# A change to a kernel

A Trainium2 kernel in raw Bass. Each change is traced through the code before it is run; then its result is given, and at the end why.

## The inputs

From the reference program:

~~~python
D_MODEL = 2048
BATCH = 1
SEQ = 256
DEPTH = 1
MEM_LEN = 256
EPS = 1e-6
DN_HEADS = 8
DN_DK = 128
DN_DV = 128
DN_CONV = 4
DN_CHUNK = 64
SWA_HEADS = 8
SWA_KV_HEADS = 2
SWA_DH = 64
WINDOW = 128
SB_HEADS = 4
SB_DH = 128
SB_BLOCK = 128
X_HEADS = 4
X_DH = 128
D_FF = 4096
FFN_CONV = 3
N_BRANCH = 3
DN_QK_WIDTH = DN_HEADS * DN_DK
DN_WIDTH = DN_HEADS * DN_DV
SWA_WIDTH = SWA_HEADS * SWA_DH
SWA_KV_WIDTH = SWA_KV_HEADS * SWA_DH
SB_WIDTH = SB_HEADS * SB_DH
X_WIDTH = X_HEADS * X_DH
IN_SIZES = (2 * DN_QK_WIDTH + DN_WIDTH, DN_WIDTH, DN_HEADS, DN_HEADS, SWA_WIDTH, 2 * SWA_KV_WIDTH, 3 * SB_WIDTH, N_BRANCH * D_MODEL)
IN_COLS = sum(IN_SIZES)
N_MIXERS = 3
N_HEADS = 16
HEAD_DIM = D_MODEL // N_HEADS
D_FF_2 = 4 * D_MODEL
CONV_WIDTH = 31
MOBA_BLOCK = 256
MOBA_TOPK = 3
MOBA_Q_CHUNK = 16
FOX_Q_BLOCK = 128
NORM_EPS = 1e-6
NEG_INF = -1e30
LAYER_MIXERS = tuple(i % N_MIXERS for i in range(DEPTH))
N_CONV = LAYER_MIXERS.count(0)
N_MOBA = LAYER_MIXERS.count(1)
def setup_inputs(seed=0):
    out = dict(first_inputs(seed))
    for name, value in second_inputs(seed + 1).items():
        if name != "x":
            out[name + "_2"] = value
    return out
def setup_inputs(seed=0):
    import zlib
    import numpy as np
    out = dict(_drawn_inputs(seed))
    spreads = {}
    factors = {'norm_mix': 3.388,
     'dn_norm': 8.0,
     'swa_sinks': 29.897,
     'norm_xattn': 8.0,
     'norm_mem': 8.0,
     'norm_ffn': 3.843,
     'norm1_g_2': 4.765,
     'norm2_g_2': 3.184,
     'conv_b_in_2': 4.668,
     'conv_ln_g_2': 4.112,
     'conv_ln_b_2': 4.734,
     'conv_b_out_2': 3.021,
     'conv_dw_b_2': 7.448}
    for name, (base, spread) in spreads.items():
        noise = np.random.default_rng([zlib.crc32(name.encode()), seed]).standard_normal(out[name].shape)
        drawn = base * np.exp(spread * noise) if base else spread * noise
        out[name] = jnp.asarray(drawn.astype(out[name].dtype))
    for name, factor in factors.items():
        out[name] = (out[name] * factor).astype(out[name].dtype)
    return out
~~~

## The kernel

This version passes the check below. Parts that the changes do not touch are left out, as marked.

~~~python
from contextlib import ExitStack, contextmanager
import concourse.bass as bass
from concourse import mybir
ALU = mybir.AluOpType
ACT = mybir.ActivationFunctionType
F32 = mybir.dt.float32
F32R = mybir.dt.float32r
AX_X = mybir.AxisListType.X
P = 128
T = 256
TT = T // P
D = 2048
KT = D // P
CH = 512
# ... lines 15 to 26 left out
MLP = 8192
# ... lines 28 to 36 left out
MOD = 6 * D
MOD_W = 1536
MOD_B = MOD_W // P
MOD_G = MOD // MOD_W
def at(base, *loops):
    for register, step in loops:
# ... lines 43 to 48 left out
    def lay(self, name, sizes, times=1):
# ... lines 50 to 52 left out
    def spot(self, name, c, *loops):
        u, ch, sizes = self.start[name]
        return Spot(u + sum(sizes[:c]), ch + c, sizes[c], loops)
class Spot:
# ... lines 57 to 59 left out
        self.pair = chunk % 2
    def slot(self, k):
        return (self.unit + k) % SLOTS
    def units(self, k):
# ... lines 64 to 71 left out
    def step(self, ins):
        ins.then_inc(self.sem, 1)
        self.n += 1
        return self.n
    def wait(self, n=None):
# ... lines 77 to 86 left out
def build_program(nc, x, mem, w_in, dn_conv, dn_a_log, dn_dt_bias, dn_norm, norm_mix, swa_sinks, w_br_dn, w_br_swa,
# ... lines 88 to 109 left out
    MLP_Q = MLP // D
    MLP_U, MLP_C = 64, 8
    plan.unit += (MLP_Q - 1) * MLP_U
    plan.chunk += (MLP_Q - 1) * MLP_C
    spot = plan.spot
# ... lines 115 to 120 left out
    groups = [
# ... lines 122 to 136 left out
    with ExitStack() as ctx:
        def sb(name, shape, dt=F32, scope=ctx):
            return scope.enter_context(nc.sbuf_tensor(name, shape, dt))
        def sem(name):
            return ctx.enter_context(nc.semaphore(name))
# ... lines 142 to 145 left out
        x_hi = sb("x_hi", [P, KT, T], F32R)
        x_lo = sb("x_lo", [P, KT, T], F32R)
        y_hi = sb("y_hi", [P, KT, T], F32R)
        y_lo = sb("y_lo", [P, KT, T], F32R)
        ident = sb("ident", [P, P])
        ones = sb("ones", [P, P])
# ... lines 152 to 159 left out
        mod = sb("mod", [P, 6 * KT])
# ... lines 161 to 166 left out
        g_sum = sb("g_sum", [2 * DN_H, T])
        beta = sb("beta", [2 * DN_H, T])
# ... lines 169 to 178 stand in the diff
            z_t = sb("z_t", [P, GROUP, T], scope=s)
            work = sb("work", [P, 4, 1024], scope=s)
# ... lines 181 to 207 left out
        with ExitStack() as s:
            cr_k = sb("cr_k", [P, X_H, T], scope=s)
            cr_v = sb("cr_v", [P, TT, CH], scope=s)
            with ExitStack() as s1:
                norm_x2 = sb("norm_x2", [P, TT, D], scope=s1)
                norm_v2 = sb("norm_v2", [P, 2, 2, T], scope=s1)
                mem_in = sb("mem_in", [P, TT, D], scope=s1)
            with ExitStack() as s1:
                cr_q = sb("cr_q", [P, X_H, T], scope=s1)
                cr_s = sb("cr_s", [P, 8, T], scope=s1)
                cr_pt = sb("cr_pt", [P, 16, P], scope=s1)
                cr_o = sb("cr_o", [P, X_H, T], scope=s1)
            with ExitStack() as s1:
                pad2 = sb("pad2", [P, 4, FF_TAPS - 1 + T], scope=s1)
                ff_g = sb("ff_g", [P, 4, T], scope=s1)
# ... lines 223 to 232 stand in the diff
            with ExitStack() as s1:
                cv_a = sb("cv_a", [P, 4, T], scope=s1)
                cv_g = sb("cv_g", [P, 4, T], scope=s1)
                pad30 = sb("pad30", [P, 4, TAPS - 1 + T], scope=s1)
                cv = sb("cv", [P, KT, T], scope=s1)
                ln_m = sb("ln_m", [P, 2, T], scope=s1)
            with ExitStack() as s1:
                ml_r = sb("ml_r", [P, 4, T], scope=s1)
                ml_t = sb("ml_t", [P, TT, CH], scope=s1)
        sums = ctx.enter_context(nc.psum_tensor("sums", [P, 2, 2, CH], F32))
        small = ctx.enter_context(nc.psum_tensor("small", [P, 4, CH], F32))
        const_made = sem("const_made")
        const_ready = sem("const_ready")
        par_loaded = sem("par_loaded")
        vec_loaded = sem("vec_loaded")
        x_loaded = sem("x_loaded")
# ... lines 249 to 261 left out
        norm_squared = sem("norm_squared")
# ... lines 263 to 265 left out
        norm_turned = sem("norm_turned")
        norm_gained = sem("norm_gained")
        norm_split = sem("norm_split")
# ... lines 269 to 327 left out
        mod_kept = sem("mod_kept")
        final_ready = sem("final_ready")
        diag_made = sem("diag_made")
        diag_summed = sem("diag_summed")
        diag_kept = sem("diag_kept")
# ... lines 333 to 355 left out
        def load_chunk(sp, s, w, row, column, width=CH):
            n = UK * CH // width
            for k in range(s.size):
                src = unit_src(w, row + k * n * P, column, width)
                if s.unit + k >= SLOTS:
                    sp.wait_ge(lo_ready, s.units(k + 1 - SLOTS))
                sp.dma_start(raw[:, s.slot(k), :].rearrange("p (t n) -> p t n", n=width),
                             src).then_inc(raw_loaded[s.slot(k)], 16)
        def round_units(act, s, first, last):
            for k in range(first, last):
                act.wait_ge(raw_loaded[s.slot(k)], s.loads(k))
# ... lines 367 to 384 stand in the diff
                for t in range(n):
                    kt = k * n + t
                    end = kt == s.size * n - 1
                    for b in range(width // P) if turned else range(TT):
                        if turned:
                            o = sums[:, s.pair, b // 2, (b % 2) * T:(b % 2 + 1) * T]
                            wh, wl = hi[:, t, b * P:(b + 1) * P], lo[:, t, b * P:(b + 1) * P]
                            ah, al = a_hi[:, k0 + kt, :], a_lo[:, k0 + kt, :]
                            first = kt == 0 and b % 2 == 0
                            steps = [(wh, ah), (wh, al), (wl, ah)]
                        else:
                            o = sums[:, s.pair, b, 0:width]
                            ah, al = a_hi[:, k0 + kt, b * P:(b + 1) * P], a_lo[:, k0 + kt, b * P:(b + 1) * P]
                            first = kt == 0
                            steps = [(ah, hi[:, t, :]), (ah, lo[:, t, :]), (al, hi[:, t, :])]
                        for i, (l, r) in enumerate(steps):
                            mm = pe.matmul(o, l, r, start=first and i == 0, stop=end and i == 2, skip_group_check=True)
                mm.then_inc(unit_used, 1)
        def chunk_sums(s):
            return sums[:, s.pair, :, :].rearrange("p a n -> p (a n)").rearrange("p (b t) -> p b t", t=T)
        NG = KT // 2
        def rms_act(act, n, src, tmp):
            for t in range(TT):
                act.activation(tmp[:, t, :], src[:, t, :], ACT.Square,
                               accum_out=stat[:, 0, t:t + 1]).then_inc(norm_squared, 1)
            act.wait_ge(norm_mean, n + 1)
            act.activation(stat[:, 2, 0:TT], stat[:, 1, 0:TT], ACT.Sqrt).then_inc(norm_root, 1)
        def rms_dve(dve, own, n):
            dve.wait_ge(norm_squared, TT * (n + 1))
            dve.tensor_scalar(stat[:, 1, 0:TT], stat[:, 0, 0:TT], 1.0 / D, EPS, ALU.mult, ALU.add).then_inc(norm_mean, 1)
# ... lines 415 to 417 left out
        def norm_act(act, n, v, gain, shift=None):
            for g in range(NG):
                act.wait_ge(norm_turned, NG * n + g + 1)
                if g >= 2:
                    act.wait_ge(norm_split, NG * n + g - 1)
                for j in range(2):
                    kt = 2 * g + j
                    ps = small[:, g % 4, j * T:(j + 1) * T]
                    if shift is None:
                        ins = act.activation(v[:, g % 2, j, :], ps, ACT.Copy, scale=gain(kt))
                    else:
# ... lines 429 to 453 stand in the diff
        def soft_dve(dve, own, n, s_t, keys, sink, pt):
            own.step(dve.tensor_reduce(stat[:, 4, :], s_t[:, :, 0:keys], AX_X, ALU.max))
            own.wait()
            if sink is not None:
# ... lines 458 to 460 left out
            dve.tensor_tensor(s_t[:, :, 0:keys], s_t[:, :, 0:keys],
                              stat[:, 4, :].unsqueeze(2).to_broadcast([P, 8, keys]), ALU.subtract).then_inc(soft_max, 1)
# ... lines 463 to 471 left out
            dve.tensor_tensor(s_t[:, :, 0:keys], s_t[:, :, 0:keys],
                              stat[:, 7, :].unsqueeze(2).to_broadcast([P, 8, keys]), ALU.mult).then_inc(soft_prob, 1)
        def soft_act(act, n, s_t, keys, sink, pt, base):
# ... lines 475 to 479 left out
            for i in range(tiles // 4):
                act.wait_ge(soft_turned, base + i + 1)
                act.activation(pt[:, 4 * i:4 * i + 4, :].rearrange("p a b -> p (a b)"), small[:, i, :],
                               ACT.Copy).then_inc(soft_kept, 1)
# ... lines 484 to 497 left out
        def mod_unit(dve, m, kt, *loops):
            dve.wait_ge(mod_loaded[m % 2], at(16 * (m // 2 + 1), *[(r, 8 * n) for r, n in loops]))
            dve.wait_ge(mod_clear, at(m // 16 + 1, *[(r, n // 16) for r, n in loops]))
            if m > 0:
                dve.wait_ge(mod_used, at(m, *loops))
            c = cond[:, kt:kt + 1] if isinstance(kt, int) else cond[:, bass.ds(kt, 1)]
            dve.scalar_tensor_tensor(out=mod_acc[:, :], in0=mod_raw[:, m % 2, :], scalar=c, in1=mod_acc[:, :],
                                     op0=ALU.mult, op1=ALU.add).then_inc(mod_used, 1)
# ... lines 506 to 510 left out
        def mod_keep(dve, q, summed):
            dve.wait_ge(mod_summed, summed)
            dve.tensor_tensor(mod[:, bass.ds(q * MOD_B, MOD_B)], small[:, 3, 0:MOD_B],
                              parm_at("mod_b", q * MOD_B, MOD_B), ALU.add).then_inc(mod_kept, 1)
# ... lines 515 to 517 left out
        def multiply_kv(pe, s):
            pe.wait_ge(bank_read[s.pair], s.reads())
            width = 2 * P
            n = UK * CH // width
            for u in range(s.size):
                pe.wait_ge(lo_ready, s.units(u + 1))
                hi = w_hi[:, s.slot(u), :].rearrange("p (t n) -> p t n", n=width)
                lo = w_lo[:, s.slot(u), :].rearrange("p (t n) -> p t n", n=width)
                for t in range(n):
                    kt = u * n + t
                    end = kt == s.size * n - 1
# ... lines 529 to 533 left out
                    for b in range(TT):
                        c = slice(b * P, (b + 1) * P)
                        for i, (l, r) in enumerate(((x_hi[:, kt, c], wh), (x_hi[:, kt, c], wl), (x_lo[:, kt, c], wh))):
                            mm = pe.matmul(sums[:, s.pair, 1, c], l, r, start=kt == 0 and b == 0 and i == 0,
# ... lines 538 to 558 stand in the diff
        w_rn = work[:, 2:4, :].rearrange("p a n -> p (a n)")
        u0, nw = w_prod[:, 0:HP], w_prod[:, HP:]
# ... lines 561 to 569 left out
        def delta_act(act, own, g):
# ... lines 571 to 588 left out
            with act.Fori(0, LEVELS) as l:
                for c in range(TT):
                    act.wait_ge(sv_prod, l * 2 + (14 * g + c + 1))
                    act.activation(w_prod[:, c * HP:(c + 1) * HP], small[:, c, :], ACT.Copy).then_inc(sv_kept, 1)
            act.wait_ge(dn_step, 4 * g + 1)
            act.activation(u0, small[:, 0, :], ACT.Copy).then_inc(dn_step_kept, 1)
            act.wait_ge(dn_step, 4 * g + 2)
            act.activation(nw, small[:, 1, :], ACT.Copy, scale=-1.0).then_inc(dn_step_kept, 1)
# ... lines 597 to 605 left out
        def delta_dve(dve, own, g):
            dve.wait_ge(dn_rnorm, 2 * g + 1)
            qk = qkv[:, 0:8, :].rearrange("p a t -> p (a t)")
            dve.tensor_tensor(qk, qk, w_rn, ALU.mult).then_inc(dn_unit, 1)
            for x in (w_x, w_xt):
                dve.tensor_copy(x.rearrange("p (a b) -> p a b", b=P),
                                ident[:, :].unsqueeze(1).to_broadcast([P, 8, P])).then_inc(sv_done, 1)
# ... lines 613 to 627 left out
            dve.tensor_tensor(split_chunk(low_t[:, :, :]), split_chunk(low_t[:, :, :]), by_chunk(beta_b[:, :, :]),
                              ALU.mult).then_inc(dn_low, 1)
            dve.wait_ge(dn_qk, g + 1)
            dve.scalar_tensor_tensor(out=qk_t[:, :, :], in0=small[:, 0:2, :], scalar=DK ** -0.5, in1=decay[:, :, :],
                                     op0=ALU.mult, op1=ALU.mult).then_inc(dn_scores, 1)
# ... lines 633 to 757 left out
        def _(sp):
            for j, group in enumerate(groups):
                r = 0
# ... lines 761 to 767 stand in the diff
            sp.dma_start(a_log[0:DN_H, :], dn_a_log.rearrange("a n -> n a")).then_inc(vec_loaded, 16)
            load_chunk(sp, spot("ab", 0), w_in0, 0, C_AB, P)
            for g in range(2):
                for m in range(4):
                    load_chunk(sp, spot("delta", 4 * g + m), w_in0, 0, m * DN_W + g * CH)
# ... lines 773 to 776 left out
            with sp.Fori(0, 4) as i:
                L = (i, *MERGE_L)
# ... lines 779 to 790 left out
            with sp.Fori(0, 2) as f:
                L = (f, FFN_U, FFN_C)
# ... lines 793 to 804 left out
            with sp.Fori(0, MLP_Q) as q:
                L = (q, MLP_U, MLP_C)
# ... lines 807 to 812 left out
            for t in range(TT):
                sp.wait_ge(h_added, ADDED)
                sp.dma_start(out[0].rearrange("(t p) d -> t p d", p=P)[t], h[:, t, :]).then_inc(out_stored, 16)
            sp.wait_ge(out_stored, 16 * TT)
        @block.gpsimd
        def _(pool):
# ... lines 819 to 840 left out
            for l in range(LEVELS):
                half = 1 << l
# ... lines 843 to 853 left out
            def load_mod(q, kt, slot):
                row = kt * P if isinstance(kt, int) else bass.ds(kt * P, P)
                src = mod_w_2[0][row if not isinstance(row, int) else slice(row, row + P), bass.ds(q * MOD_W, MOD_W)]
                pool.dma_start(mod_raw[:, slot, :], src).then_inc(mod_loaded[slot], 16)
# ... lines 858 to 863 left out
            with pool.Fori(1, MOD_G) as q:
                with pool.Fori(0, KT // 2) as v:
                    for j in range(2):
                        pool.wait_ge(mod_used, at(j - 1, (q, KT), (v, 2)))
                        load_mod(q, v * 2 + j, j)
            pool.wait_ge(ff_split, 8)
            pool.wait_ge(mod_kept, MOD_G)
            pool.dma_start(final_b[:, :], norm_final.rearrange("(a n) -> a n", a=1).to_broadcast([P, D])).then_inc(wide_loaded, 16)
            pool.dma_start(bias_b[:, :], conv_b_out_2.to_broadcast([P, D])).then_inc(wide_loaded, 16)
        @block.scalar
        def _(act):
# ... lines 875 to 880 stand in the diff
                act.wait_ge(par_turned, j + 1)
                act.activation(par[:, col[group[0][0]]:col[group[0][0]] + n], small[:, j % 4, 0:n],
                               ACT.Copy).then_inc(par_kept, 1)
            act.wait_ge(par_kept, len(groups))
            act.activation(cond[:, :], parm("c", 0, KT), ACT.Silu).then_inc(cond_made, 1)
# ... lines 886 to 893 stand in the diff
            act.wait_ge(vec_loaded, 48)
            act.activation(a_exp[:, :], a_log[:, :], ACT.Exp)
            finished(s)
            act.activation(beta[:, :], sums[0:2 * DN_H, s.pair, 0, 0:T], ACT.Sigmoid)
            act.activation(work[0:2 * DN_H, 0, 0:T], sums[0:2 * DN_H, s.pair, 0, 0:T], ACT.Identity,
                           bias=dt_b[:, 0:1]).then_inc(bank_read[s.pair], 1)
# ... lines 900 to 902 left out
            act.activation(work[0:2 * DN_H, 1, 0:T], work[0:2 * DN_H, 1, 0:T], ACT.Ln, bias=1.0).then_inc(ab_log, 1)
            for g in range(2):
                for m in range(4):
# ... lines 906 to 908 left out
                    if m < 3:
                        if 3 * g + m:
                            act.wait_ge(tap_done, 4 * DN_TAPS * (3 * g + m))
                        act.activation(pad3[:, :, DN_TAPS - 1:], chunk_sums(s), ACT.Copy).then_inc(bank_read[s.pair], 1)
# ... lines 913 to 921 left out
            act.activation(win_q[:, :, :], chunk_sums(s), ACT.Copy, scale=WIN_DH ** -0.5).then_inc(bank_read[s.pair], 1)
# ... lines 923 to 926 left out
            act.activation(win_v[:, :, :].rearrange("p a b -> p (a b)"), sums[:, s.pair, 1, 0:T],
                           ACT.Copy).then_inc(bank_read[s.pair], 1)
            act.wait_ge(win_twice, 1)
            act.activation(win_k2[:, :, :], small[:, 0:2, 0:T], ACT.Copy).then_inc(win_twice_kept, 1)
            for n, (q, keys) in enumerate(((1, 2 * P), (0, P))):
                soft_act(act, n, soft_s, keys, sinks, soft_pt, 4 * n)
                act.wait_ge(heads_out, n + 1)
                act.activation(heads_o[:, :, q * P:(q + 1) * P], small[:, 0, :].rearrange("p (a b) -> p a b", b=P),
                               ACT.Copy).then_inc(heads_kept, 1)
            for m, (to, scale) in enumerate(((st_q, ST_DH ** -0.5), (st_k, 1.0))):
# ... lines 937 to 939 left out
                act.activation(to[:, :, :], chunk_sums(s), ACT.Copy, scale=scale).then_inc(bank_read[s.pair], 1)
# ... lines 941 to 943 left out
            act.activation(st_v[:, :, :], sums[:, s.pair, :, :], ACT.Copy).then_inc(bank_read[s.pair], 1)
# ... lines 945 to 947 left out
            act.activation(st_e[:, :, :], st_e[:, :, :], ACT.Ln, bias=1.0).then_inc(st_log, 1)
# ... lines 949 to 952 left out
            act.activation(heads_o[:, :, :], small[:, 0:2, :].rearrange("p a n -> p (a n)").rearrange("p (b t) -> p b t", t=T),
                           ACT.Copy).then_inc(heads_kept, 1)
            act.wait_ge(y_split, 4)
            with act.Fori(0, 4) as i:
                L = (i, *MERGE_L)
# ... lines 958 to 969 left out
            act.wait_ge(unit_used, spot("mem_kv", 0).unit)
# ... lines 971 to 977 left out
            act.activation(cr_k[:, :, :], chunk_sums(s), ACT.Copy).then_inc(bank_read[s.pair], 1)
# ... lines 979 to 981 left out
            act.activation(cr_v[:, :, :], sums[:, s.pair, :, :], ACT.Copy).then_inc(bank_read[s.pair], 1)
# ... lines 983 to 988 left out
            act.activation(cr_q[:, :, :], chunk_sums(s), ACT.Copy, scale=X_DH ** -0.5).then_inc(bank_read[s.pair], 1)
            soft_act(act, 2, cr_s, T, None, cr_pt, 6)
            act.wait_ge(heads_out, 4)
            act.activation(cr_o[:, :, :], small[:, 0:2, :].rearrange("p a n -> p (a n)").rearrange("p (b t) -> p b t", t=T),
                           ACT.Copy).then_inc(heads_kept, 1)
# ... lines 994 to 999 left out
            with act.Fori(0, 2) as f:
                L = (f, FFN_U, FFN_C)
                with act.Fori(0, 4) as i:
# ... lines 1003 to 1005 left out
                    act.activation(pad2[:, :, FF_TAPS - 1:], chunk_sums(s), ACT.Copy).then_inc(bank_read[s.pair], 1)
# ... lines 1007 to 1011 left out
                    act.activation(pad2[:, :, FF_TAPS - 1:], chunk_sums(s), ACT.Copy).then_inc(bank_read[s.pair], 1)
                with act.Fori(0, 2) as i:
                    for m in range(2):
                        s = spot("ffn_down", m, L, (i, 16, 2))
                        round_units(act, s, *ahead(s))
            L = (1, FFN_U, FFN_C)
# ... lines 1018 to 1027 stand in the diff
                finished(s)
                for b in range(4):
                    ins = act.activation(cv_a[:, b, :], chunk_sums(s)[:, b, :], ACT.Identity, bias=parm_at("b_in", i * 4 + b))
# ... lines 1031 to 1034 left out
                for b in range(4):
                    ins = act.activation(cv_g[:, b, :], chunk_sums(s)[:, b, :], ACT.Sigmoid,
                                         bias=parm_at("b_in", i * 4 + (KT + b)))
                ins.then_inc(bank_read[s.pair], 1)
            act.wait_ge(ln_sum, 1)
            act.activation(ln_m[:, 0, :], small[:, 0, 0:T], ACT.Copy, scale=1.0 / D).then_inc(ln_mean, 1)
# ... lines 1041 to 1054 left out
            with act.Fori(0, 2) as i:
                for m in range(2):
                    s = spot("conv_out", m, (i, 16, 2))
                    round_units(act, s, *ahead(s))
# ... lines 1059 to 1065 stand in the diff
                        s = spot("mlp_up", m, L, (i, 16, 2))
                        round_units(act, s, *ahead(s))
                        finished(s)
                        act.activation(ml_r[:, :, :], chunk_sums(s), ACT.Relu).then_inc(bank_read[s.pair], 1)
            def down(L, i, last):
                for m in range(2):
                    s = spot("mlp_down", m, L, (i, 16, 2))
                    round_units(act, s, *ahead(s, last and m == 1))
            with act.Fori(0, MLP_Q - 1) as q:
                L = (q, MLP_U, MLP_C)
# ... lines 1076 to 1078 left out
            L = (MLP_Q - 1, MLP_U, MLP_C)
# ... lines 1080 to 1083 left out
        def _(dve):
            own = Own(dve, dve_own)
            def finished(s):
                dve.wait_ge(unit_used, s.units(s.size))
            def add_sums(s, column):
                finished(s)
                c = h[:, :, column:column + CH] if isinstance(column, int) else h[:, :, bass.ds(column, CH)]
# ... lines 1091 to 1102 stand in the diff
            a, e = work[0:2 * DN_H, 0, 0:T], work[0:2 * DN_H, 1, 0:T]
            dve.wait_ge(bank_read[s.pair], s.reads(1))
            dve.scalar_tensor_tensor(out=e, in0=a, scalar=-1.0, in1=a, op0=ALU.mult, op1=ALU.max).then_inc(ab_abs, 1)
# ... lines 1106 to 1110 left out
            for c in range(TT):
                dve.tensor_tensor_scan(g_sum[:, c * P:(c + 1) * P], ones[0:2 * DN_H, :], a[:, c * P:(c + 1) * P], 0.0,
                                       ALU.mult, ALU.add).then_inc(ab_sum, 1)
# ... lines 1114 to 1163 left out
            with own.loop(4, 3) as i:
                L = (i, *MERGE_L)
                clear_mod()
# ... lines 1167 to 1176 stand in the diff
                    gs = spot("merge", m - 3, L)
                    dve.wait_ge(bank_read[gs.pair], gs.reads(1))
                    dve.tensor_tensor(gate[:, m - 3, :, :], chunk_sums(s), gate[:, m - 3, :, :],
                                      ALU.mult).then_inc(bank_read[s.pair], 1)
# ... lines 1181 to 1216 left out
            with own.loop(2, 8) as f:
                L = (f, FFN_U, FFN_C)
                clear_mod()
# ... lines 1220 to 1226 stand in the diff
                            for b in range(4):
                                o, u = to[:, b, :], pad2[:, b, j:j + T]
                                w = parm_at("ffn_conv", at(2 * FF // P * j + FF // P * m + b, (f, KT), (i, 4)))
                                if j == 0:
                                    ins = dve.tensor_scalar(o, u, w, None, ALU.mult)
                                else:
# ... lines 1233 to 1240 stand in the diff
                    own.wait()
                    own.step(dve.tensor_copy(y_hi[:, bass.ds(i * 4, 4), :], ff_v[:, :, :]))
                    own.wait()
                    dve.tensor_tensor(y_lo[:, bass.ds(i * 4, 4), :], ff_v[:, :, :],
                                      y_hi[:, bass.ds(i * 4, 4), :].bitcast(F32), ALU.subtract).then_inc(ff_split, 1)
                mod_keep(dve, at(4, (f, 2)), at(5, (f, 2)))
                clear_mod()
# ... lines 1248 to 1258 stand in the diff
                dve.scalar_tensor_tensor(out=h[:, t, :], in0=h[:, t, :], scalar=stat[:, 3, t:t + 1], in1=final_b[:, :],
                                         op0=ALU.mult, op1=ALU.mult).then_inc(final_ready, 1)
            dve.wait_ge(mod_kept, MOD_G)
            own.step(dve.scalar_tensor_tensor(out=eff[:, :], in0=mod[:, KT:2 * KT], scalar=1.0, in1=parm("n1", 0, KT),
                                              op0=ALU.add, op1=ALU.mult))
# ... lines 1264 to 1270 stand in the diff
                rest_units(dve, s, *ahead(s))
                dve.wait_ge(bank_read[s.pair], s.reads(1))
                s = spot("conv_in", 1, (i, 16, 2))
                rest_units(dve, s, *ahead(s))
                dve.wait_ge(bank_read[s.pair], s.reads(1))
                dve.tensor_tensor(pad30[:, :, TAPS - 1:], cv_a[:, :, :], cv_g[:, :, :], ALU.mult).then_inc(glu_done, 1)
# ... lines 1277 to 1289 left out
            for j in range(4):
                c = cv[:, 4 * j:4 * j + 4, :]
                dve.tensor_tensor(c, c, ln_m[:, 0:1, :].to_broadcast([P, 4, T]), ALU.subtract).then_inc(ln_centred, 1)
            dve.wait_ge(ln_rstd, 1)
            for j in range(4):
                c = cv[:, 4 * j:4 * j + 4, :]
                dve.tensor_tensor(c, c, ln_m[:, 1:2, :].to_broadcast([P, 4, T]), ALU.mult).then_inc(ln_normed, 1)
            for j in range(4):
                c = cv[:, 4 * j:4 * j + 4, :]
                dve.wait_ge(ln_silu, j + 1)
                own.step(dve.tensor_copy(y_hi[:, 4 * j:4 * j + 4, :], c))
                own.wait()
# ... lines 1302 to 1308 stand in the diff
                    rest_units(dve, s, *ahead(s))
                    finished(s)
                    c = bass.ds(at(m * CH, (i, 2 * CH)), CH)
                    wide = (P, TT, CH)
# ... lines 1313 to 1319 stand in the diff
                                              op0=ALU.add, op1=ALU.mult))
# ... lines 1321 to 1328 stand in the diff
                        s = spot("mlp_up", m, L, (i, 16, 2))
                        rest_units(dve, s, *ahead(s))
                        dve.wait_ge(bank_read[s.pair], s.reads(1))
                        own.step(dve.tensor_tensor(ml_r[:, :, :], ml_r[:, :, :], ml_r[:, :, :], ALU.mult))
                        own.wait()
                        y = bass.ds(i * 8 + 4 * m, 4)
                        own.step(dve.tensor_copy(y_hi[:, y, :], ml_r[:, :, :]))
                        own.wait()
                        dve.tensor_tensor(y_lo[:, y, :], ml_r[:, :, :], y_hi[:, y, :].bitcast(F32),
                                          ALU.subtract).then_inc(ml_split, 1)
            def down(L, i, last):
                for m in range(2):
                    s = spot("mlp_down", m, L, (i, 16, 2))
# ... lines 1342 to 1348 stand in the diff
            with own.loop(MLP_Q - 1, 8) as q:
                L = (q, MLP_U, MLP_C)
                up(L)
                with dve.Fori(0, 2) as i:
                    down(L, i, False)
            L = (MLP_Q - 1, MLP_U, MLP_C)
# ... lines 1355 to 1358 left out
        def _(pe):
            pe.wait_ge(const_ready, 1)
            pe.wait_ge(par_loaded, 16 * n_par_loads)
            for j, group in enumerate(groups):
                n = sum(a.shape[0] for _, a in group)
                if j >= 4:
# ... lines 1365 to 1372 stand in the diff
                    ins = pe.transpose(small[:, 0, 32 * a + 16 * c:32 * a + 16 * (c + 1)], rows16[:, c * P:(c + 1) * P],
                                       ident[0:2 * DN_H, 0:2 * DN_H])
# ... lines 1375 to 1434 left out
            with pe.Fori(0, 4) as i:
                L = (i, *MERGE_L)
                for m in range(3):
                    multiply(pe, spot("merge", m, L), x_hi, x_lo, True)
                for m, k0 in ((3, 0), (4, 8), (5, 12)):
                    multiply(pe, spot("merge", m, L), y_hi, y_lo, True, k0=k0)
                mod_sum(pe, at(KT, (i, KT)))
            pe.wait_ge(merged, 4)
            with pe.Fori(0, 2) as i:
# ... lines 1444 to 1454 stand in the diff
                for q in range(TT):
                    ins = pe.matmul(small[:, b, q * T:(q + 1) * T], cr_q[:, b, q * P:(q + 1) * P], cr_k[:, b, :],
# ... lines 1457 to 1465 left out
                                        start=k == 0, stop=k == 1, skip_group_check=True)
            ins.then_inc(heads_out, 1)
# ... lines 1468 to 1477 stand in the diff
                with pe.Fori(0, 2) as i:
                    pe.wait_ge(ff_split, at(4, (f, 4)))
# ... lines 1480 to 1489 stand in the diff
            for kt in range(KT):
                ins = pe.matmul(small[:, 0, 0:T], ones[:, :], cv[:, kt, :], start=kt == 0, stop=kt == KT - 1)
            ins.then_inc(ln_sum, 1)
            for j in range(4):
                pe.wait_ge(ln_square, j + 1)
                for b in range(4):
                    ins = pe.matmul(small[:, 1, 0:T], ones[:, :], (cv_a, cv_g)[j % 2][:, b, :],
                                    start=j == 0 and b == 0, stop=j == 3 and b == 3)
                ins.then_inc(ln_var, 1)
            pe.wait_ge(cv_split, 4)
# ... lines 1500 to 1516 stand in the diff
        'mlp_w2_2', 'conv_w_in_2', 'conv_b_in_2', 'conv_dw_w_2', 'conv_dw_b_2', 'conv_ln_g_2', 'conv_ln_b_2',
# ... lines 1518 to 1532 left out
~~~

## The check

Each version is built for the chip and then run in the instruction-level simulator with its race detector on. The run must end, and the outputs must be finite and agree with the reference within bounds. A version can fail by a data race, a semaphore race, a deadlock, NaN or inf, wrong values, a read of memory that it has not written, or a refusal by the build. The simulator fills memory that was never written with NaN and refuses most reads of bytes that still belong to an earlier tile.

## Change 1, to the kernel above

~~~diff
--- before.py
+++ after.py
@@ -169,10 +169,9 @@
         stat = sb("stat", [P, 8, 8])
         eps_col = sb("eps_col", [P, 1])
         with ExitStack() as s:
-            rows_in = sb("rows_in", [P, len(groups), P], scope=s)
-        with ExitStack() as s:
             norm_x = sb("norm_x", [P, TT, D], scope=s)
             norm_v = sb("norm_v", [P, 2, 2, T], scope=s)
+            rows_in = sb("rows_in", [P, len(groups), P], scope=s)
         with ExitStack() as s:
             pad3 = sb("pad3", [P, GROUP, DN_TAPS - 1 + T], scope=s)
             qkv = sb("qkv", [P, 3 * GROUP, T], scope=s)
@@ -223,10 +222,10 @@
                 ff_v = sb("ff_v", [P, 4, T], scope=s1)
         mods.close()
         with ExitStack() as s:
-            gate_b = sb("gate_b", [P, D], scope=s)
+            gate_b = sb("gate_b", [P, 2, D], scope=s)
             bias_b = sb("bias_b", [P, D], scope=s)
-            diag = sb("diag", [P, 4, P], scope=s)
             with ExitStack() as s1:
+                diag = sb("diag", [P, KT, P], scope=s1)
                 norm_x3 = sb("norm_x3", [P, TT, D], scope=s1)
                 norm_v3 = sb("norm_v3", [P, 2, 2, T], scope=s1)
                 final_b = sb("final_b", [P, D], scope=s1)
@@ -367,18 +366,23 @@
                 if s.unit + k >= SLOTS:
                     act.wait_ge(unit_used, s.units(k + 1 - SLOTS))
                 act.activation(w_hi[:, s.slot(k), :], raw[:, s.slot(k), :], ACT.Copy).then_inc(hi_ready, 1)
-        def rest_units(dve, s, first, last):
+        def rest_units(dve, s, first, last, between=None, times=0):
             for k in range(first, last):
                 dve.wait_ge(hi_ready, s.units(k + 1))
                 dve.tensor_tensor(w_lo[:, s.slot(k), :], raw[:, s.slot(k), :], w_hi[:, s.slot(k), :].bitcast(F32),
                                   ALU.subtract).then_inc(lo_ready, 1)
+                n, of = k - first, last - first
+                for j in range(n * times // of, (n + 1) * times // of):
+                    between(j)
         def ahead(s, last=False):
             return SLOTS, s.size + (0 if last else SLOTS)
-        def multiply(pe, s, a_hi, a_lo, turned, width=CH, k0=0):
+        def multiply(pe, s, a_hi, a_lo, turned, width=CH, k0=0, before=None):
             if s.chunk >= 2:
                 pe.wait_ge(bank_read[s.pair], s.reads())
             n = UK * CH // width
             for k in range(s.size):
+                if before is not None:
+                    before(k * n, (k + 1) * n)
                 pe.wait_ge(lo_ready, s.units(k + 1))
                 hi = w_hi[:, s.slot(k), :].rearrange("p (t n) -> p t n", n=width)
                 lo = w_lo[:, s.slot(k), :].rearrange("p (t n) -> p t n", n=width)
@@ -429,25 +433,34 @@
                         ins = act.activation(v[:, g % 2, j, :], ps, ACT.Identity, scale=gain(kt), bias=shift(kt))
                 ins.then_inc(norm_gained, 1)
         def norm_dve(dve, own, n, src, tmp, v, a_hi, a_lo):
+            scale_rows(dve, src, tmp)
+            split_channels(dve, own, n, v, a_hi, a_lo)
+        def scale_rows(dve, src, tmp):
             for t in range(TT):
                 dve.tensor_scalar(tmp[:, t, :], src[:, t, :], stat[:, 3, t:t + 1], None, ALU.mult).then_inc(norm_scaled, 1)
+        def split_channels(dve, own, n, v, a_hi, a_lo):
             for g in range(NG):
                 dve.wait_ge(norm_gained, NG * n + g + 1)
                 own.step(dve.tensor_copy(a_hi[:, 2 * g:2 * g + 2, :], v[:, g % 2, :, :]))
                 own.wait()
                 dve.tensor_tensor(a_lo[:, 2 * g:2 * g + 2, :], v[:, g % 2, :, :],
                                   a_hi[:, 2 * g:2 * g + 2, :].bitcast(F32), ALU.subtract).then_inc(norm_split, 1)
-        def norm_pe(pe, n, tmp):
+        def norm_pe(pe, n, tmp, s, a_hi, a_lo, turned, width=CH):
+            def turn(first, last):
+                for g in range(first, last):
+                    if g >= 4:
+                        pe.wait_ge(norm_gained, NG * n + g - 3)
+                    for j in range(2):
+                        for t in range(TT):
+                            ins = pe.transpose(small[:, g % 4, j * T + t * P:j * T + (t + 1) * P],
+                                               tmp[:, t, (2 * g + j) * P:(2 * g + j + 1) * P], ident[:, :])
+                    ins.then_inc(norm_turned, 1)
+            def before(tile, end):
+                turn(min(tile // 2 + 4, NG), min(end // 2 + 4, NG))
+                pe.wait_ge(norm_split, NG * n + end // 2)
             pe.wait_ge(norm_scaled, TT * (n + 1))
-            for g in range(NG):
-                if g >= 4:
-                    pe.wait_ge(norm_gained, NG * n + g - 3)
-                for j in range(2):
-                    for t in range(TT):
-                        ins = pe.transpose(small[:, g % 4, j * T + t * P:j * T + (t + 1) * P],
-                                           tmp[:, t, (2 * g + j) * P:(2 * g + j + 1) * P], ident[:, :])
-                ins.then_inc(norm_turned, 1)
-            pe.wait_ge(norm_split, NG * (n + 1))
+            turn(0, 4)
+            multiply(pe, s, a_hi, a_lo, turned, width, before=before)
         def win_scores(b, keys):
             at_ = (4 * (b % 2) + b // 2) * keys
             return small[:, at_ // CH, at_ % CH:at_ % CH + keys]
@@ -538,21 +551,22 @@
                                            stop=end and i == 2, skip_group_check=True)
                 mm.then_inc(unit_used, 1)
         def wide_dve(dve, n, blk):
+            if n:
+                dve.wait_ge(diag_summed, 4 * n)
+            m = mod[:, blk * KT:(blk + 1) * KT].unsqueeze(2).to_broadcast([P, KT, P])
+            dve.tensor_tensor(diag[:, :, :], ident[:, :].unsqueeze(1).to_broadcast([P, KT, P]), m,
+                              ALU.mult).then_inc(diag_made, 1)
+        def wide_pe(pe, n):
+            pe.wait_ge(diag_made, n + 1)
             for j in range(4):
-                if n or j:
-                    dve.wait_ge(diag_summed, 4 * n + j)
-                m = mod[:, blk * KT + 4 * j:blk * KT + 4 * j + 4].unsqueeze(2).to_broadcast([P, 4, P])
-                dve.tensor_tensor(diag[:, :, :], ident[:, :].unsqueeze(1).to_broadcast([P, 4, P]), m,
-                                  ALU.mult).then_inc(diag_made, 1)
-        def wide_pe(pe, n):
-            for j in range(4):
-                pe.wait_ge(diag_made, 4 * n + j + 1)
-                pe.matmul(small[:, j, :], ones[:, :], diag[:, :, :].rearrange("p a b -> p (a b)"), start=True,
-                          stop=True).then_inc(diag_summed, 1)
+                if n:
+                    pe.wait_ge(diag_kept, j + 1)
+                pe.matmul(small[:, j, :], ones[:, :], diag[:, 4 * j:4 * j + 4, :].rearrange("p a b -> p (a b)"),
+                          start=True, stop=True).then_inc(diag_summed, 1)
         def wide_act(act, n):
             for j in range(4):
                 act.wait_ge(diag_summed, 4 * n + j + 1)
-                act.activation(gate_b[:, j * CH:(j + 1) * CH], small[:, j, :], ACT.Copy, bias=1.0).then_inc(diag_kept, 1)
+                act.activation(gate_b[:, n, j * CH:(j + 1) * CH], small[:, j, :], ACT.Copy, bias=1.0).then_inc(diag_kept, 1)
         HP = GROUP * P
         w_x, w_xt, w_off, w_prod = (work[:, i, :] for i in range(4))
         w_sq = work[:, 0:2, :].rearrange("p a n -> p (a n)")
@@ -761,7 +775,6 @@
                 for _, a in group:
                     sp.dma_start(rows_in[r:r + a.shape[0], j, :], a).then_inc(par_loaded, 16)
                     r += a.shape[0]
-            sp.dma_start(h[:, :, :], x[0].rearrange("(t p) d -> p t d", p=P)).then_inc(x_loaded, 16)
             sp.dma_start(sinks[:, :], swa_sinks.to_broadcast([P, WIN_H])).then_inc(vec_loaded, 16)
             sp.wait_ge(const_made, 1)
             sp.dma_start(dt_b[0:DN_H, :], dn_dt_bias.rearrange("a n -> n a")).then_inc(vec_loaded, 16)
@@ -875,6 +888,9 @@
             own = Own(act, act_own)
             def finished(s, more=0):
                 act.wait_ge(unit_used, s.units(s.size))
+            act.dma_start(h[:, :, :], x[0].rearrange("(t p) d -> p t d", p=P)).then_inc(x_loaded, 16)
+            act.wait_ge(x_loaded, 16)
+            rms_act(act, 0, h, norm_x)
             act.wait_ge(const_ready, 1)
             for j, group in enumerate(groups):
                 n = sum(a.shape[0] for _, a in group)
@@ -886,8 +902,6 @@
             round_units(act, spot("ab", 0), 0, 2)
             round_units(act, spot("delta", 0), 0, 2)
             act.wait_ge(eps_made, 1)
-            act.wait_ge(x_loaded, 16)
-            rms_act(act, 0, h, norm_x)
             norm_act(act, 0, norm_v, lambda kt: parm("mix", kt))
             s = spot("ab", 0)
             round_units(act, s, *ahead(s))
@@ -1018,10 +1032,11 @@
             added(act, spot("ffn_down", 0, L, (1, 16, 2)), spot("ffn_down", 1, L, (1, 16, 2)))
             act.wait_ge(mod_kept, MOD_G)
             rms_act(act, 4, h, norm_x3)
+            for n in range(2):
+                wide_act(act, n)
             act.wait_ge(final_ready, TT)
             rms_act(act, 5, h, norm_x3)
             norm_act(act, 4, norm_v3, lambda kt: eff[:, kt:kt + 1], lambda kt: mod[:, kt:kt + 1])
-            wide_act(act, 0)
             with act.Fori(0, 4) as i:
                 s = spot("conv_in", 0, (i, 16, 2))
                 round_units(act, s, *ahead(s))
@@ -1059,7 +1074,6 @@
             act.wait_ge(h_added, 4)
             rms_act(act, 6, h, norm_x3)
             norm_act(act, 5, norm_v3, lambda kt: eff[:, kt:kt + 1], lambda kt: mod[:, 3 * KT + kt:3 * KT + kt + 1])
-            wide_act(act, 1)
             def up(L):
                 with act.Fori(0, 2) as i:
                     for m in range(2):
@@ -1091,12 +1105,13 @@
                 dve.tensor_tensor(c, sums[:, s.pair, :, :], c, ALU.add).then_inc(bank_read[s.pair], 1)
             def clear_mod():
                 dve.memset(mod_acc[:, :], 0.0).then_inc(mod_clear, 1)
-            rest_units(dve, spot("ab", 0), 0, 2)
-            rest_units(dve, spot("delta", 0), 0, 2)
             dve.memset(eps_col[:, :], EPS).then_inc(eps_made, 1)
             dve.wait_ge(x_loaded, 16)
             rms_dve(dve, own, 0)
-            norm_dve(dve, own, 0, h, norm_x, norm_v, x_hi, x_lo)
+            scale_rows(dve, h, norm_x)
+            rest_units(dve, spot("ab", 0), 0, 2)
+            rest_units(dve, spot("delta", 0), 0, 2)
+            split_channels(dve, own, 0, norm_v, x_hi, x_lo)
             own.step(dve.memset(pad3[:, :, 0:DN_TAPS - 1], 0.0))
             s = spot("ab", 0)
             rest_units(dve, s, *ahead(s))
@@ -1167,10 +1182,8 @@
                 kt = 0
                 for m, units in enumerate((5, 5, 4, 2, 0, 0)):
                     s = spot("merge", m, L)
-                    rest_units(dve, s, *ahead(s))
-                    for _ in range(units):
-                        mod_unit(dve, kt, kt, (i, KT))
-                        kt += 1
+                    rest_units(dve, s, *ahead(s), lambda j: mod_unit(dve, kt + j, kt + j, (i, KT)), units)
+                    kt += units
                     if m < 3:
                         continue
                     finished(s)
@@ -1220,7 +1233,8 @@
                 with own.loop(4, 2) as i:
                     for m, to in enumerate((ff_g, ff_v)):
                         s = spot("ffn_up", m, L, (i, 16, 2))
-                        rest_units(dve, s, *ahead(s))
+                        rest_units(dve, s, *ahead(s), lambda j: mod_unit(dve, 4 * KT + 2 * m + j, i * 4 + (2 * m + j),
+                                                                         (f, 2 * KT), (i, 4)), 2)
                         dve.wait_ge(bank_read[s.pair], s.reads(1))
                         base = TAPS_DN + 4 * FF_TAPS * m
                         for j in range(FF_TAPS):
@@ -1233,8 +1247,6 @@
                                     dve.wait_ge(tap_done, at(base + 4 * (j - 1) + b + 1, (f, 32 * FF_TAPS), (i, 8 * FF_TAPS)))
                                     ins = dve.scalar_tensor_tensor(out=o, in0=u, scalar=w, in1=o, op0=ALU.mult, op1=ALU.add)
                                 ins.then_inc(tap_done, 1)
-                        for k in range((0, 3)[m], (3, 4)[m]):
-                            mod_unit(dve, 4 * KT + k, i * 4 + k, (f, 2 * KT), (i, 4))
                     dve.wait_ge(tap_done, at(TAPS_DN + 8 * FF_TAPS, (f, 32 * FF_TAPS), (i, 8 * FF_TAPS)))
                     dve.wait_ge(silu_done, at(1, (f, 4), (i, 1)))
                     own.step(dve.tensor_tensor(ff_v[:, :, :], ff_v[:, :, :], ff_g[:, :, :], ALU.mult))
@@ -1248,11 +1260,13 @@
                 with dve.Fori(0, 2) as i:
                     for m in range(2):
                         s = spot("ffn_down", m, L, (i, 16, 2))
-                        rest_units(dve, s, *ahead(s))
-                        for k in range(4 * m, 4 * m + 4):
-                            mod_unit(dve, 5 * KT + k, i * 8 + k, (f, 2 * KT), (i, 8))
+                        rest_units(dve, s, *ahead(s), lambda j: mod_unit(dve, 5 * KT + 4 * m + j, i * 8 + (4 * m + j),
+                                                                         (f, 2 * KT), (i, 8)), 4)
                         add_sums(s, at(m * CH, (i, 2 * CH)))
                 mod_keep(dve, at(5, (f, 2)), at(6, (f, 2)))
+            dve.wait_ge(mod_kept, MOD_G)
+            wide_dve(dve, 0, 2)
+            wide_dve(dve, 1, 5)
             rms_dve(dve, own, 4)
             dve.wait_ge(wide_loaded, 32)
             for t in range(TT):
@@ -1264,7 +1278,6 @@
             dve.wait_ge(final_ready, TT)
             rms_dve(dve, own, 5)
             norm_dve(dve, own, 4, h, norm_x3, norm_v3, x_hi, x_lo)
-            wide_dve(dve, 0, 2)
             own.step(dve.memset(pad30[:, :, 0:TAPS - 1], 0.0))
             with dve.Fori(0, 4) as i:
                 s = spot("conv_in", 0, (i, 16, 2))
@@ -1302,7 +1315,7 @@
                 dve.tensor_tensor(y_lo[:, 4 * j:4 * j + 4, :], c, y_hi[:, 4 * j:4 * j + 4, :].bitcast(F32),
                                   ALU.subtract).then_inc(cv_split, 1)
             tmp = cv_a[:, :, :].rearrange("p a b -> p (a b)").rearrange("p (t n) -> p t n", n=CH)
-            dve.wait_ge(diag_kept, 4)
+            dve.wait_ge(diag_kept, 8)
             with own.loop(2, 2) as i:
                 for m in range(2):
                     s = spot("conv_out", m, (i, 16, 2))
@@ -1313,7 +1326,7 @@
                     dve.tensor_tensor(tmp, sums[:, s.pair, :, :], bias_b[:, c].unsqueeze(1).to_broadcast(wide),
                                       ALU.add).then_inc(bank_read[s.pair], 1)
                     dve.wait_ge(bank_read[s.pair], s.reads(1))
-                    own.step(dve.tensor_tensor(tmp, tmp, gate_b[:, c].unsqueeze(1).to_broadcast(wide), ALU.mult))
+                    own.step(dve.tensor_tensor(tmp, tmp, gate_b[:, 0, c].unsqueeze(1).to_broadcast(wide), ALU.mult))
                     own.wait()
                     dve.tensor_tensor(h[:, :, c], h[:, :, c], tmp, ALU.add).then_inc(h_added, 1)
             own.step(dve.scalar_tensor_tensor(out=eff[:, :], in0=mod[:, 4 * KT:5 * KT], scalar=1.0, in1=parm("n2", 0, KT),
@@ -1321,8 +1334,6 @@
             dve.wait_ge(h_added, 4)
             rms_dve(dve, own, 6)
             norm_dve(dve, own, 5, h, norm_x3, norm_v3, x_hi, x_lo)
-            wide_dve(dve, 1, 5)
-            dve.wait_ge(diag_kept, 8)
             def up(L):
                 with own.loop(2, 4) as i:
                     for m in range(2):
@@ -1342,7 +1353,7 @@
                     rest_units(dve, s, *ahead(s, last and m == 1))
                     finished(s)
                     c = bass.ds(at(m * CH, (i, 2 * CH)), CH)
-                    dve.tensor_tensor(ml_t[:, :, :], sums[:, s.pair, :, :], gate_b[:, c].unsqueeze(1).to_broadcast((P, TT, CH)),
+                    dve.tensor_tensor(ml_t[:, :, :], sums[:, s.pair, :, :], gate_b[:, 1, c].unsqueeze(1).to_broadcast((P, TT, CH)),
                                       ALU.mult).then_inc(bank_read[s.pair], 1)
                     dve.wait_ge(bank_read[s.pair], s.reads(1))
                     dve.tensor_tensor(h[:, :, c], h[:, :, c], ml_t[:, :, :], ALU.add).then_inc(h_added, 1)
@@ -1365,8 +1376,7 @@
                     pe.wait_ge(par_kept, j - 3)
                 pe.transpose(small[:, j % 4, 0:n], rows_in[0:n, j, :], ident[0:n, 0:n]).then_inc(par_turned, 1)
             pe.wait_ge(par_kept, len(groups))
-            norm_pe(pe, 0, norm_x)
-            multiply(pe, spot("ab", 0), x_hi, x_lo, True, P)
+            norm_pe(pe, 0, norm_x, spot("ab", 0), x_hi, x_lo, True, P)
             pe.wait_ge(ab_sum, TT)
             for a, rows16 in enumerate((g_sum, beta)):
                 for c in range(TT):
@@ -1444,11 +1454,9 @@
                 for m in range(2):
                     multiply(pe, spot("mix_out", m, (i, 16, 2)), m_hi, m_lo, False)
             pe.wait_ge(mod_kept, 4)
-            norm_pe(pe, 1, norm_x2)
-            multiply(pe, spot("mem_kv", 0), y_hi, y_lo, True)
+            norm_pe(pe, 1, norm_x2, spot("mem_kv", 0), y_hi, y_lo, True)
             multiply(pe, spot("mem_kv", 1), y_hi, y_lo, False)
-            norm_pe(pe, 2, norm_x2)
-            multiply(pe, spot("cross_q", 0), x_hi, x_lo, True)
+            norm_pe(pe, 2, norm_x2, spot("cross_q", 0), x_hi, x_lo, True)
             for s in (spot("mem_kv", 0), spot("mem_kv", 1), spot("cross_q", 0)):
                 pe.wait_ge(bank_read[s.pair], s.reads(1))
             for b in range(X_H):
@@ -1468,10 +1476,9 @@
             pe.wait_ge(y_split, 5)
             for m in range(4):
                 multiply(pe, spot("cross_out", m), y_hi, y_lo, False)
-            norm_pe(pe, 3, norm_x2)
-            with pe.Fori(0, 2) as f:
+            def half(f, first):
                 L = (f, FFN_U, FFN_C)
-                with pe.Fori(0, 4) as i:
+                with pe.Fori(first, 4) as i:
                     for m in range(2):
                         multiply(pe, spot("ffn_up", m, L, (i, 16, 2)), x_hi, x_lo, True)
                 mod_sum(pe, at(5 * KT, (f, 2 * KT)))
@@ -1480,10 +1487,17 @@
                     for m in range(2):
                         multiply(pe, spot("ffn_down", m, L, (i, 16, 2)), y_hi, y_lo, False)
                 mod_sum(pe, at(6 * KT, (f, 2 * KT)))
+            norm_pe(pe, 3, norm_x2, spot("ffn_up", 0), x_hi, x_lo, True)
+            multiply(pe, spot("ffn_up", 1), x_hi, x_lo, True)
+            half(0, 1)
+            half(1, 0)
             pe.wait_ge(mod_kept, MOD_G)
-            norm_pe(pe, 4, norm_x3)
-            wide_pe(pe, 0)
-            with pe.Fori(0, 4) as i:
+            for n in range(2):
+                wide_pe(pe, n)
+            pe.wait_ge(diag_kept, 8)
+            norm_pe(pe, 4, norm_x3, spot("conv_in", 0), x_hi, x_lo, True)
+            multiply(pe, spot("conv_in", 1), x_hi, x_lo, True)
+            with pe.Fori(1, 4) as i:
                 for m in range(2):
                     multiply(pe, spot("conv_in", m, (i, 16, 2)), x_hi, x_lo, True)
             pe.wait_ge(cv_tap, 4 * 4 * TAPS)
@@ -1500,17 +1514,24 @@
             with pe.Fori(0, 2) as i:
                 for m in range(2):
                     multiply(pe, spot("conv_out", m, (i, 16, 2)), y_hi, y_lo, False)
-            norm_pe(pe, 5, norm_x3)
-            wide_pe(pe, 1)
-            with pe.Fori(0, MLP_Q) as q:
-                L = (q, MLP_U, MLP_C)
-                with pe.Fori(0, 2) as i:
-                    for m in range(2):
-                        multiply(pe, spot("mlp_up", m, L, (i, 16, 2)), x_hi, x_lo, True)
+            def up(L, i):
+                for m in range(2):
+                    multiply(pe, spot("mlp_up", m, L, (i, 16, 2)), x_hi, x_lo, True)
+            def down(L, q):
                 with pe.Fori(0, 2) as i:
                     pe.wait_ge(ml_split, at(4, (q, 4)))
                     for m in range(2):
                         multiply(pe, spot("mlp_down", m, L, (i, 16, 2)), y_hi, y_lo, False)
+            norm_pe(pe, 5, norm_x3, spot("mlp_up", 0), x_hi, x_lo, True)
+            multiply(pe, spot("mlp_up", 1), x_hi, x_lo, True)
+            L = (0, MLP_U, MLP_C)
+            up(L, 1)
+            down(L, 0)
+            with pe.Fori(1, MLP_Q) as q:
+                L = (q, MLP_U, MLP_C)
+                with pe.Fori(0, 2) as i:
+                    up(L, i)
+                down(L, q)
 _INS = ['x', 'mem', 'w_in', 'dn_conv', 'dn_a_log', 'dn_dt_bias', 'dn_norm', 'norm_mix', 'swa_sinks', 'w_br_dn',
         'w_br_swa', 'w_br_sb', 'w_o', 'norm_xattn', 'norm_mem', 'w_xq', 'w_xkv', 'w_xo', 'norm_ffn', 'w_up',
         'ffn_conv', 'w_down', 'norm_final', 'c_2', 'norm1_g_2', 'norm2_g_2', 'mod_w_2', 'mod_b_2', 'mlp_w1_2',
~~~

### Trace

1. Hunks in order.
- `rows_in` moves into the scope of `norm_x`/`norm_v`. `gate_b` becomes `[P, 2, D]`. `diag` becomes `[P, KT, P]` and moves into the `norm_x3` scope.
- `rest_units` gets `between, times`; `multiply` gets `before`.
- `norm_dve` is split into `scale_rows` and `split_channels`. `norm_pe` interleaves its transposes with the first chunk's matmuls (`small` banks 0 to 3, `norm_turned`, `norm_split`).
- `wide_dve`/`wide_pe`/`wide_act` use one product per gate, with `diag_made`, `diag_summed`, `diag_kept`.
- The `x` load moves from SP to ACT, and `rms_act(0)` comes before the parameters.
- DVE runs both `wide` calls before the final norm, ACT both after its `rms_act(4)`; DVE reorders its start; the `mod_unit` calls move into `rest_units`.
- PE peels the first chunks of ffn, conv_in and mlp, through `half`, `up` and `down`.

2. `norm_x` is now written while `rows_in` is still being loaded. Can they share bytes? Both are entered in one `ExitStack`, so they are disjoint. The `pad3` scope reuses both, but ACT writes `pad3` only after the `ab` chunk, DVE's `pad3` memset follows all `norm_gained` of norm 0, hence PE's transposes of `norm_x`, and PE's last read of `rows_in` precedes `par_kept`, which ACT itself produces. No overlap in time there.

3. Start-up cycle. ACT issues the `h` DMA, waits `x_loaded` 16, squares twice (`norm_squared` 2), then waits `norm_mean` 1. DVE does the `eps_col` memset, waits `x_loaded`, then `norm_squared` 2, and increments `norm_mean`. Neither side needs `const_ready` first. Then DVE's `scale_rows` overwrites `norm_x` after both squares, and its `rest_units` waits `hi_ready`, which ACT gives after the parameter loop. PE serves that loop from `rows_in`, waiting only on the constants and `par_loaded`. The pool lines that make the constants are left out; nothing printed writes `norm_x` from there.

4. `norm_pe` for `ab`. The pre-rounding of two `ab` units and two `delta` units, with `ahead` starting at `SLOTS`, gives SLOTS = 4. Chunks of 8 units over 16 tiles give UK = 2, so width 128 has n = 8 and 2 units. `turn(0, 4)` fills banks 0 to 3. `before(0, 8)` calls `turn(4, 8)`: g = 4 waits `norm_gained` 1, g = 7 waits 4; then it waits `norm_split` 4. `before(8, 16)` turns nothing and waits `norm_split` 8. The tiles read, 0 to 7 and then 8 to 15, are exactly those split. Each bank is rewritten only once ACT has read its previous group.

5. Width 512: n = 2, 8 units. k = 0 turns g = 4 and waits `norm_split` 8n+1; k = 3 turns g = 7; k = 4 to 7 turn none; k = 7 waits 8n+8. Can this deadlock? Group 7 is turned only after units 0, 1 and 2 are multiplied, while ACT and DVE stay in their norm loops until group 7. Units 0 to 3 must therefore already be in `lo_ready`. `ahead(s)` returns `SLOTS, s.size + SLOTS`, so by the end of the previous chunk's pass the next four are prepared. Their waits `units(k + 1 - SLOTS)` need only the units of earlier chunks, which PE multiplies before the norm. That holds for norms 3, 4 and 5 from printed calls. The ACT and DVE lines around mem_kv and cross_q are left out; the unit scheme itself is continuous.

6. Do DVE's writes to `a_hi` race with the running matmuls? DVE writes tiles 2g and 2g+1, while PE reads only tiles up to the waited split. Older reads of the same buffer precede the first transposes in PE order, and the Trainium skill's TensorE page has matmuls starting and completing in program order. `norm_gained`, which DVE waits, derives from those transposes.

7. Wide gates. DVE waits `mod_kept` 8 (4 merges plus 2·2 in ffn = MOD_G), makes `diag`, and for n = 1 waits `diag_summed` 4. PE for n = 0 sums into banks 0 to 3; for n = 1 it waits `diag_made` 2 and `diag_kept` j+1 before bank j. ACT runs `rms_act(4)` first, needing `norm_mean` from DVE after `wide_dve(1)`; that needs only PE's n = 0 sums, which need no ACT step. ACT then drains 8 banks. PE waits `diag_kept` 8 before norm 4's transposes. No cycle and no bank meeting.

8. Operands: `diag[:, 4*j:4*j+4, :]` is 512 columns, one bank. `gate_b[:, n, ...]` is written for both n, and read as `[:, 0, c]` after `diag_kept` 8 and as `[:, 1, c]` later on the same engine. `mod` blocks 2 and 5 are complete by then.

9. Reused bytes after `mods.close()`. The scope now has `gate_b` 16 KiB, `bias_b` 8, then `diag` 8, `norm_x3` 16, `norm_v3` 4, `final_b` 8: 60 KiB. The earlier phase holds `cr_k`, `cr_v`, `norm_x2`, `norm_v2`, `mem_in` at 44 KiB, plus `mod_raw` at 12 and `mod_acc` at 6 if those sit in `mods`: 62 KiB. The whole total cannot be formed; growth stays under that peak. Writers: ACT's `gate_b` follows its `mod_kept` 8 wait, so after every `mod_acc` and `mod_raw` use. Pool's loads wait `ff_split` 8 and `mod_kept`. DVE's `diag` also follows `mod_kept`.

10. Next scope: `cv_a` lies at the bytes of `diag`. ACT writes it after waiting `diag_summed` 8, so PE's reads are over. DVE's `pad30` memset overlays `norm_x3` after all `norm_gained` of norm 4, hence after all transposes. In norm 5 `norm_x3` overlays `cv`, behind ACT's `h_added` 4. `diag` is no longer rewritten there, so it cannot hit live data.

11. `between` counts. Merge: 5+5+4+2 = 16 calls, with kt advanced after each chunk and the lambda called before that. ffn_up: n = 3 and 7 give j = 0 and 1, so 2m+j covers 0 to 3 per i. ffn_down: 4m+j covers 0 to 7. The order of m, the slot parity and the `mod_used` waits are kept. `mod_unit` waits only on pool loads, on `mod_clear` issued earlier, and on DVE's own `mod_used`; pool's printed load loop waits only `mod_used`.

12. Peeled loops. ffn: chunks (f=0, i=0), then `Fori(1, 4)`, then `half(1, 0)`. conv_in: i = 0, then 1 to 3. mlp: q = 0, i = 0 peeled, `up(L, 1)`, `down(L, 0)` waits `ml_split` 4, then q = 1 to 3. Every chunk appears once, in order. Integer loop values already occur in `L = (1, FFN_U, FFN_C)`. `mod_sum` gets 80 and 96 for f = 0; its bank 3 is free because norm 3's last `norm_split` wait precedes it.

13. No fault found. The riskiest access is PE's matmul on partly split `a_hi`, closed by `pe.wait_ge(norm_split, NG * n + end // 2)`. The remaining doubt lies in left-out constant building and space. The forecast is that the version passes.

Verdict before the run: it passes the check (chance of passing: 84 in 100).

### Result

The version passed the check.

## Why change 1 passed

A near version failed with a data race:

~~~text
RaceCondition: Single-core race (core 0)
WRITE(norm_x) without proper synchronization with prior op WRITE(rows_in) that updates par_loaded to 16, but this WRITE only waited on par_loaded >= 0. The prior op is SDMA packets on HWDGE queue of SP (qSPDynamicHW) engines 0,1,2,3,4,5,6,7,8,9,10,11,12,13,14,15 (#0 on engine 0).
Prior Instruction I-52 :  SP DMACopy out=[dt.float32@rows_in_set:[[1280, 16], [1, 128]]] in=[dt.float32@in_norm_mix_dram_set:[[128, 16], [1, 128]]] queue=qSPDynamicHW mode=Copy oob_is_err=True cce_op=AluOpType.bypass single_packet=False ant_dge_precooked=True  update:S[par_loaded]+=16
[cut]
~~~

From that version to this one:

~~~diff
--- before.py
+++ after.py
@@ -170,8 +170,7 @@
         eps_col = sb("eps_col", [P, 1])
         with ExitStack() as s:
-            rows_in = sb("rows_in", [P, len(groups), P], scope=s)
-        with ExitStack() as s:
             norm_x = sb("norm_x", [P, TT, D], scope=s)
             norm_v = sb("norm_v", [P, 2, 2, T], scope=s)
+            rows_in = sb("rows_in", [P, len(groups), P], scope=s)
         with ExitStack() as s:
             pad3 = sb("pad3", [P, GROUP, DN_TAPS - 1 + T], scope=s)
~~~

The place most likely to break was the early start of norm 0. ACT now issues the `h` load and runs `rms_act(act, 0, h, norm_x)` before `act.wait_ge(const_ready, 1)` and before the parameter loop, so `norm_x` is written after waiting on `x_loaded` only. In the near version `rows_in` stood in its own closed `ExitStack`, so `norm_x` took over its bytes. The message shows the result: `WRITE(norm_x)` against the SP DMA `WRITE(rows_in)`, I-52, with the write having "only waited on par_loaded >= 0".

The line that keeps this version right is `rows_in = sb("rows_in", [P, len(groups), P], scope=s)`, placed in the same scope after `norm_x` and `norm_v`. All three are then live together and have disjoint bytes, so no order between the parameter loads and the squares is needed.

In the kernel before the change the sharing was protected by order. PE waits `par_loaded` before its transposes, ACT waits `par_turned` for each group in the parameter loop, and only later did it call `rms_act(act, 0, h, norm_x)`.

The rule, that a write to bytes still being loaded must be ordered after that load, comes from the message and the allocation scopes in the code. On a chip the late DMA could overwrite squares or scaled rows (not run).

The trace in hindsight. Step 2 decided it: it asked whether `norm_x` and `rows_in` share bytes and closed that with "Both are entered in one `ExitStack`, so they are disjoint", which is exactly what the near version lacks. Its counts hold on recount: 16 merge calls, `norm_split` 8 for the last unit of a norm, `diag_kept` 8, MOD_G 8.

Three steps claim too much. Step 12: "its bank 3 is free because norm 3's last `norm_split` wait precedes it" holds for the first `mod_sum` but the later ones are not covered by that wait. Step 5 says its condition holds for norms 3, 4 and 5 "from printed calls", but the ACT and DVE calls for `cross_out`, the chunk before norm 3, are left out; it also asks for units 0 to 3, though PE turns group 7 before it waits for unit 3, so only units 0 to 2 must be ready by then. Step 3 says PE waits "only on the constants and `par_loaded`", but from the fifth group on it also waits `par_kept`, which ACT gives in the same loop.

Steps 3, 5 and 9 rested partly on left-out lines: the constants, the calls around `mem_kv`, `cross_q` and `cross_out`, and the scope of `mods`. The pass settles those doubts for the simulator only.

To carry over. When a buffer's first write is moved earlier, list the tensors whose closed scopes gave it their bytes, and check that the new position still waits for their loads and readers, or that the tensors now share one open scope.
